# A change to a kernel

A Trainium2 kernel in raw Bass for eight cores. Each change is traced through the code before it is run; then its result is given, and at the end why.

## The inputs

From the reference program:

~~~python
D_MODEL = 2048
BATCH = 8
SEQ = 2048
DEPTH = 4
CHUNK = 64
QBLK = 128
EPS = 1e-6
A_HEADS = 8
A_NOPE = 128
A_ROPE = 64
A_VDIM = 128
A_QLORA = 512
A_KVLORA = 256
ROPE_THETA = 10000.0
B_HEADS = 8
B_HDIM = 128
B_PREV = 8
B_BAND = (B_PREV + 1) * CHUNK
REL_CLIP = 128
SG_WIDTH = D_MODEL
SG_GROUPS = 8
SG_LEN = 128
A_WIDTH = A_HEADS * A_VDIM
B_WIDTH = B_HEADS * B_HDIM
AB_WIDTH = A_WIDTH + B_WIDTH
AB_IN = A_QLORA + A_KVLORA + A_ROPE + 3 * B_WIDTH + AB_WIDTH
N_EVEN = (DEPTH + 1) // 2
N_ODD = DEPTH // 2
kernel_name = "hybrid_mla_bandattn_gmlp_sandwich_adaln"
def setup_inputs(seed: int = 0) -> dict:
    key = jax.random.key(seed)
    ks = jax.random.split(key, 20)
    f32 = jnp.float32
    nrm = lambda k, shp, s: jax.random.normal(k, shp, f32) * s
    return {
        "x": nrm(ks[0], (BATCH, SEQ, D_MODEL), 1.0),
        "c": nrm(ks[1], (BATCH, D_MODEL), 1.0),
        "w_mod": nrm(ks[2], (DEPTH, D_MODEL, 3 * D_MODEL), 0.5 * D_MODEL ** -0.5),
        "b_mod": nrm(ks[3], (DEPTH, 3 * D_MODEL), 0.01),
        "g_pre": 1.0 + nrm(ks[4], (DEPTH, D_MODEL), 0.05),
        "g_post": 1.0 + nrm(ks[5], (DEPTH, D_MODEL), 0.05),
        "ab_w_in": nrm(ks[6], (N_EVEN, D_MODEL, AB_IN), D_MODEL ** -0.5),
        "a_g_q": 1.0 + nrm(ks[7], (N_EVEN, A_QLORA), 0.05),
        "a_w_uq": nrm(ks[8], (N_EVEN, A_QLORA, A_HEADS * (A_NOPE + A_ROPE)), A_QLORA ** -0.5),
        "a_g_kv": 1.0 + nrm(ks[9], (N_EVEN, A_KVLORA), 0.05),
        "a_w_ukv": nrm(ks[10], (N_EVEN, A_KVLORA, A_HEADS * (A_NOPE + A_VDIM)), A_KVLORA ** -0.5),
        "b_rel_bias": nrm(ks[11], (N_EVEN, B_HEADS, 2 * REL_CLIP + 1), 0.5),
        "ab_w_out": nrm(ks[12], (N_EVEN, AB_WIDTH, D_MODEL), AB_WIDTH ** -0.5),
        "sg_w_in": nrm(ks[13], (N_ODD, D_MODEL, 3 * SG_WIDTH), D_MODEL ** -0.5),
        "sg_ln_g": 1.0 + nrm(ks[14], (N_ODD, SG_WIDTH), 0.05),
        "sg_ln_b": nrm(ks[15], (N_ODD, SG_WIDTH), 0.01),
        "sg_w_s": nrm(ks[16], (N_ODD, SG_GROUPS, SG_LEN, SG_LEN), 0.5 * SG_LEN ** -0.5),
        "sg_b_s": 1.0 + nrm(ks[17], (N_ODD, SG_GROUPS, SG_LEN), 0.05),
        "sg_w_out": nrm(ks[18], (N_ODD, SG_WIDTH, D_MODEL), SG_WIDTH ** -0.5),
    }
~~~

## The kernel

This version passes the check below. Parts that the changes do not touch are left out, as marked.

~~~python
import numpy as np
from contextlib import ExitStack
import concourse.bass as bass
import concourse.mybir as mybir
from concourse.bass_utils import run_bass_kernel_spmd
F32 = mybir.dt.float32
BF16 = mybir.dt.bfloat16
AF = mybir.ActivationFunctionType
ALU = mybir.AluOpType
AX = mybir.AxisListType
S = 2048
D = 2048
# ... lines 13 to 20 left out
        self.first = tables["first"]
        self.values = tables.setdefault("sem_" + name, {})
    def up(self, key, by=1):
        self.n += by
        self.values[key] = self.n
        return by
    def also(self, key):
        self.values[key] = self.n
# ... lines 29 to 34 left out
    def wait_ge(self, sema, key, less=0):
        v = sema.at(key) - less
        if v > self.seen.get(sema.name, 0):
            self.seen[sema.name] = v
            self.e.wait_ge(sema.h, v)
# ... lines 40 to 43 left out
        self.first = tables["first"]
        self.sema = sema
        self.held = {}
    def put(self, b, key):
        old = self.held.get(b)
        self.held[b] = key
        self.of[key] = b
        if old is None or self.first:
            return self.sema["mm"], "start"
        return self.sema[self.out[old]], ("out", old)
    def at(self, key):
        return self.of.get(key, 0) if self.first else self.of[key]
    def taken(self, key, sema):
        self.out[key] = sema.name
        sema.also(("out", key))
# ... lines 59 to 61 left out
    def put(self, buf, key):
        old = self.held.get(buf)
        self.held[buf] = key
        return "start" if old is None else ("done", old)
# ... lines 66 to 85 left out
IN_SLABS = (("bq0", "bq", 0, 832), ("bq1", "bq", 4, 1344), ("bk0", "bk", 0, 1856), ("bk1", "bk", 4, 2368),
# ... lines 87 to 102 left out
def odd_final(stage, k):
    j, s = divmod(k - MOD_FROM, MOD_EVERY)
# ... lines 105 to 107 left out
CARRIED = {1: 13, 3: 14, 4: 15}
VALUE_UNITS = [(t, cg) for t in range(15) for cg in range(4)] + [(15, cg) for cg in (2, 3, 0, 1)]
# ... lines 110 to 167 stand in the diff
        return nc.dram_tensor(name, list(shape), dt, kind="ExternalInput").ap()
    def dscr(name, shape, dt):
# ... lines 170 to 201 left out
    QR = dscr("QR", [8, 128, S], BF16)
# ... lines 203 to 207 left out
    GT = dscr("GT", [S, D], BF16)
# ... lines 209 to 211 left out
    with es:
        def sb(name, shape, dt):
            return es.enter_context(nc.sbuf_tensor(name, list(shape), dt))
        A = sb("A", [128, 16 * 2048], BF16)
        A3 = A[:].rearrange("p (k t) -> p k t", t=2048)
        AR = sb("AR", [128, 142 * 512], BF16)
# ... lines 218 to 224 left out
        identb = sb("identb", [128, 128], BF16)
# ... lines 226 to 230 left out
        crep_t = sb("crep_t", [128, 16], F32)
        first_t = AR[:, 72400:72496].bitcast(F32)
        ccol_t = AR[:, 72496:72528].bitcast(F32)
        mcol = sb("mcol", [128, 32], F32)
        lng_t = sb("lng_t", [128, 32], F32)
        lnb_t = sb("lnb_t", [128, 32], F32)
# ... lines 237 to 243 stand in the diff
            return H(i).bitcast(F32)
        def Fs(j):
# ... lines 246 to 250 left out
        mrows = AR[0:32, 72400:72656].bitcast(F32)
        ident32 = AR[0:32, 72336:72400].bitcast(F32)
# ... lines 253 to 262 stand in the diff
        def vst(s):
            return AR[:, 65536 + 516 * s:65536 + 516 * s + 516].rearrange("p (h c) -> p h c", c=129)
        def mblock(stage, i):
            if stage < 0:
                return A[:, 4096 * (i % 7):4096 * (i % 7) + 4096].bitcast(F32)
            return AR[:, 32768 + 4096 * (i % 3):32768 + 4096 * (i % 3) + 4096].bitcast(F32)
        def macc(stage):
            return A[:, 7 * 4096:8 * 4096].bitcast(F32) if stage < 0 else AR[:, 45056:49152].bitcast(F32)
# ... lines 271 to 302 stand in the diff
            return r // 3
        Ev = Fs(4).rearrange("p (c i) -> p c i", i=128)
# ... lines 305 to 310 left out
        UB = [AR[:, 70656:72704], HB[0], HB[1]]
# ... lines 312 to 314 left out
        def sema(name):
            semas[name] = Sema(es, nc, name, tables)
            return semas[name]
        mm = sema("mm")
        mm.values["start"] = 0
        act_done = sema("act_done")
        dve_done = sema("dve_done")
        pool_done = sema("pool_done")
        ld_const = sema("ld_const")
        ld_ident = sema("ld_ident")
        ld_col = sema("ld_col")
        ld_w = [sema("ld_w%d" % i) for i in range(4)]
        ld_mod = [sema("ld_mod%d" % i) for i in range(7)]
        ld_blk = [sema("ld_blk%d" % i) for i in range(3)]
        ld_cst = [sema("ld_cst%d" % i) for i in range(2)]
        st_v = [sema("st_v%d" % i) for i in range(4)]
        ld_v = {2: sema("ld_v2"), 3: sema("ld_v3")}
        st_row = sema("st_row")
        ld_rep = sema("ld_rep")
        ld_x = [sema("ld_x%d" % i) for i in range(3)]
# ... lines 335 to 346 stand in the diff
            return ld_blk[i % 3] if stage % 2 == 1 and stage > 0 else ld_mod[i % mring(stage)]
        def eslot(key):
            name, l, i = key
            return FM_AT.get((name, i), i % 4)
# ... lines 351 to 360 left out
        def pe_program(e):
# ... lines 362 to 375 left out
            def transposes(n, t):
                pe.wait_ge(dve_done, ("h", n, t))
                for q in range(2):
                    pe.wait_ge(*banks.put(6 + q, ("tr", n, t, q)))
                    tp = bank(6 + q).bitcast(BF16)
# ... lines 381 to 383 left out
                    ins.then_inc(mm.h, mm.up(("tr", n, t, q)))
# ... lines 385 to 487 left out
            def even_projection(l):
# ... lines 489 to 496 left out
                for name, h in HEAD_ORDER:
# ... lines 498 to 500 left out
                    elif name == "va":
                        b0 = nfm()
                        for i in range(4 * h, 4 * h + 4):
# ... lines 504 to 506 left out
                            pe.wait_ge(*banks.put(b, key))
                            for kc in range(2):
                                ins = e.matmul(bank(b), cn[:, 4 + kc, t * 128:(t + 1) * 128], wkv4[:, kc, 4 * half:4 * half + 4, 128:256],
                                               start=kc == 0, stop=kc == 1)
                            ins.then_inc(mm.h, mm.up(key))
                        if h == 7:
                            mm.also(("done", w))
                    else:
                        c0 = 0 if name == "qn" else 128
# ... lines 516 to 520 left out
                for s in range(40):
                    name, fam, blk0, c0 = IN_SLABS[s // 4]
# ... lines 523 to 530 left out
                    else:
                        for t in range(4 * (s % 4), 4 * (s % 4) + 4):
                            b = nb()
                            key = (fam, l, 16 * blk0 + t)
                            pe.wait_ge(*banks.put(b, key))
                            for kc in range(16):
                                ins = e.matmul(bank(b), A3[:, kc, t * 128:(t + 1) * 128], wv[:, kc, :], start=kc == 0, stop=kc == 15)
# ... lines 538 to 572 stand in the diff
                                fresh = opened.get(ob) != (p, g)
                                if fresh:
                                    pe.wait_ge(*banks.put(ob, ("ob", l, p, g, ob)))
                                    opened[ob] = (p, g)
                                c = qt * 128 - c0
                                ins = e.matmul(regions(ob)[:, r % 3, :], pt(it)[:, h, c:c + 128], hv(p)[:, kt, h, :],
                                               start=fresh, stop=kt == 4 * g + qt, skip_group_check=True)
# ... lines 580 to 595 stand in the diff
                k = 0
                for fc in range(16):
                    cg, cb = fc // 4, fc % 4
                    for kind, tg in fc_units(fc):
# ... lines 600 to 606 left out
                        pe.wait_ge(*banks.put(b, key))
                        for kc in range(16):
                            ins = e.matmul(bank(b), wv[:, kc, cb * 128:(cb + 1) * 128], A3[:, kc, tg * 512:(tg + 1) * 512],
                                           start=kc == 0, stop=kc == 15)
                        ins.then_inc(mm.h, mm.up(key))
# ... lines 612 to 623 left out
            def spatial_turn(l):
                pe.wait_ge(dve_done, ("wsmask", l))
                for half in range(2):
                    b = b6()
                    key = ("wsT", l, half)
                    pe.wait_ge(*banks.put(b, key))
                    for j in range(4):
                        ins = e.matmul(bank(b)[:, j * 128:(j + 1) * 128], wsb[:, half * 4 + j, :], identb[:], start=True, stop=True)
                    ins.then_inc(mm.h, mm.up(key))
                pe.wait_ge(ld_bs, l)
                for half in range(2):
                    b = b6()
                    key = ("bsr", l, half)
                    pe.wait_ge(*banks.put(b, key))
# ... lines 638 to 688 left out
        def act_program(e):
# ... lines 690 to 771 left out
            def even_projection(l):
# ... lines 773 to 800 left out
                for i in range(64):
# ... lines 802 to 804 left out
                    act.wait_ge(st_e[s], key, less=16)
                    e.activation(out=H(12 + s)[:, 0:512], in_=bank(banks.at(key)), func=AF.Silu
                                 ).then_inc(act_done.h, act_done.up(("e", key)))
                    banks.taken(key, act_done)
            def take_values(key):
                if not on_dve(key, key[2]):
                    s = eslot(key)
                    act.wait_ge(mm, key)
                    act.wait_ge(dve_done, ("vones", key[1]))
                    act.wait_ge(st_v[s], key, less=16)
                    e.activation(out=vst(s)[:, :, 0:128], in_=bank(banks.at(key)).rearrange("p (h c) -> p h c", c=128), func=AF.Copy
# ... lines 816 to 835 stand in the diff
                k = 0
                for fc in range(16):
                    for kind, tg in fc_units(fc):
                        if kind == "g":
# ... lines 840 to 843 left out
                            elif k == 4:
# ... lines 845 to 851 left out
            def odd_values(l):
                for t in range(16):
# ... lines 854 to 862 left out
                    for cg in range(4):
                        key = ("v", l, t, cg)
                        e.activation(out=H(14 + t % 2)[:, cg * 512:(cg + 1) * 512], in_=bank(banks.at(key)), func=AF.Identity,
                                     bias=bn[:, c + 28:c + 29], scale=bn[:, c + 27:c + 28]
# ... lines 867 to 878 left out
        def dve_program(e):
# ... lines 880 to 1052 left out
            def even_projection(l):
# ... lines 1054 to 1100 left out
                for s in range(40):
                    name, fam, blk0, c0 = IN_SLABS[s // 4]
                    if even_final(l, s) is not None:
# ... lines 1104 to 1106 left out
                    elif fam == "bv":
                        for t in range(4 * (s % 4), 4 * (s % 4) + 4):
# ... lines 1109 to 1158 stand in the diff
                                      bank(3).bitcast(BF16).rearrange("p (h q) -> p h q", q=512)
                                      ).then_inc(dve_done.h, dve_done.up(("y", l, p, g)))
                        banks.taken(key, dve_done)
            def odd_projection(l):
# ... lines 1163 to 1177 left out
                def between(k):
# ... lines 1179 to 1194 left out
                    if k == 9:
                        dve.wait_ge(dve_done, ("bsr", l, 1))
                        dve.wait_ge(st_x[1], (l - 1, 13))
                        for half in range(2):
                            key = ("wss", l, half)
                            dve.wait_ge(mm, key)
                            for fc2 in range(8 * half, 8 * half + 8):
                                g = fc2 // 2
                                e.scalar_tensor_tensor(Ev[:, fc2, :], bank(banks.at(key))[:, (g % 4) * 128:(g % 4 + 1) * 128],
                                                       lnb_t[:, i * 16 + fc2:i * 16 + fc2 + 1], bsr[:, g * 128:(g + 1) * 128],
                                                       ALU.mult, ALU.add).then_inc(dve_done.h, dve_done.up(("Ev", l)))
# ... lines 1206 to 1270 left out
        def pool_program(e):
            pool = Engine(e)
            slabs = Slabs()
            def slab(key):
                kind, l = key[0], key[1]
                i = l // 2
                b = SLAB[key]
                pool.wait_ge(mm, slabs.put(b, key))
                def load(src, nkc, ncols, width=None):
                    view = WB[b][:, 0:nkc * (width or ncols)].rearrange("p (k c) -> p k c", c=width or ncols)
                    e.dma_start(out=view[:, :, 0:ncols], in_=src.rearrange("(k p) c -> p k c", p=128)
                                ).then_inc(ld_w[b].h, ld_w[b].up(key, 16))
                if kind == "q":
                    load(ab_w_in[i][:, 0:512], 16, 512)
                elif kind == "kv":
                    load(ab_w_in[i][:, 512:832], 16, 320, 384)
                elif kind == "ukv":
                    load(a_w_ukv[i], 2, 2048)
                elif kind == "uq":
                    wq4 = WB[b].rearrange("p (k h c) -> p k h c", k=4, c=256)
                    for kc in range(4):
                        e.dma_start(out=wq4[:, kc, :, 0:192], in_=a_w_uq[i, kc * 128:(kc + 1) * 128, :].rearrange("p (h c) -> p h c", c=192)
                                    ).then_inc(ld_w[b].h, ld_w[b].up(key, 16))
                elif kind == "out":
                    cg = key[2]
                    load((ab_w_out if l % 2 == 0 else sg_w_out)[i][:, cg * 512:(cg + 1) * 512], 16, 512)
                elif kind in ("u", "g", "v"):
                    c0 = {"u": 0, "v": 2048, "g": 4096}[kind] + key[2] * 512
                    load(sg_w_in[i][:, c0:c0 + 512], 16, 512)
                else:
                    c0 = [col for name, fam, blk0, col in IN_SLABS if name == kind][0]
                    load(ab_w_in[i][:, c0:c0 + 512], 16, 512)
# ... lines 1303 to 1330 left out
            def even_projection(l):
# ... lines 1332 to 1336 left out
                pool.wait_ge(mm, ("done", ("uq", l)))
                for i in range(3):
                    mod_block(l, i)
                slab((IN_SLABS[3][0], l))
                for s in range(-1, 40):
                    for i in even_slot(l, s + 1):
                        if i >= 3:
                            mod_block(l, i)
# ... lines 1345 to 1391 stand in the diff
                pool.wait_ge(st_x[2], (l - 1, 14))
                e.dma_start(out=wsb, in_=sg_w_s[l // 2].rearrange("g i j -> i g j")).then_inc(ld_ws.h, ld_ws.up(l, 16))
                later = {15: [("u", l, 2), ("g", l, 2)], 31: [("u", l, 3), ("g", l, 3)], 47: [("v", l, 0), ("v", l, 1)]}
                for k in range(64):
                    for key in later.get(k, ()):
                        slab(key)
# ... lines 1398 to 1407 left out
            def spatial(l, n, q):
# ... lines 1409 to 1411 left out
                e.tensor_tensor(A3[:, 4 * q:4 * q + 4, n * 128:(n + 1) * 128], tmp, ugb(n)[:, 4 * q:4 * q + 4, :], ALU.mult
                                ).then_inc(pool_done.h, pool_done.up(("sp", l, n, q)))
            e.dma_start(out=identb[:], in_=ident_d[:, :]).then_inc(ld_ident.h, ld_ident.up(0, 16))
# ... lines 1415 to 1430 left out
        def sp_program(e):
# ... lines 1432 to 1472 left out
            def store_fm(key):
                s = eslot(key)
                if key[0] != "qn":
                    sp.wait_ge(dve_done, ("e", key + (3 if key[0] == "qr" else 2,)))
                if key[0] != "qr":
                    sp.wait_ge(act_done, ("e", key + (3,)))
                e.dma_start(out=FM_DST[key[0]][key[2]], in_=H(12 + s)).then_inc(st_e[s].h, st_e[s].up(key, 16))
            def store_values(key, dst, t, half):
                s = eslot(key)
                done = dve_done if on_dve(key, key[2]) else act_done
                sp.wait_ge(done, ("e", key))
                c = AR[:, 65536 + 516 * s:65536 + 516 * s + 516]
                e.dma_start(out=dst[t * 128:(t + 1) * 128, half * 516:(half + 1) * 516], in_=c).then_inc(st_v[s].h, st_v[s].up(key, 16))
            def even_projection(l):
# ... lines 1487 to 1501 left out
                for s in range(40):
                    name, fam, blk0, c0 = IN_SLABS[s // 4]
# ... lines 1504 to 1507 left out
                    for t in range(4 * (s % 4), 4 * (s % 4) + 4):
                        if fam == "bv":
                            store_values(("bv", l, 16 * blk0 + t), BV, t, blk0)
                        elif fam == "gt":
                            key = ("gt", l, 16 * blk0 + t)
                            k = eslot(key)
# ... lines 1514 to 1577 stand in the diff
                    sp.wait_ge(mm, ("ytr", l, 7, 3))
                    load_x(l, 2)
                else:
# ... lines 1581 to 1584 left out
                    sp.wait_ge(pool_done, ("sp", l, 15, 3))
# ... lines 1586 to 1598 left out
            def load_ug(l, n):
                if n >= 2:
                    sp.wait_ge(pool_done, ("sp", l, n - 2, 3))
# ... lines 1602 to 1701 left out
    first = np.concatenate([col(b0[2048:4096]), col(b0[0:2048]), col(np.asarray(inputs["g_pre"], dtype=f)[0])], axis=1)
# ... lines 1703 to 1732 left out
~~~

## The check

Each version is built for the chip and then run in the instruction-level simulator with its race detector on. The run must end, and the outputs must be finite and agree with the reference within bounds. A version can fail by a data race, a semaphore race, a deadlock, NaN or inf, wrong values, a read of memory that it has not written, or a refusal by the build. The simulator fills memory that was never written with NaN and refuses most reads of bytes that still belong to an earlier tile. The race detector takes semaphore waits and drains, with what follows from them, as order. Queue order serves between TensorE's matmuls and transposes, except in the row-tile case below; on another engine it does not order a compute instruction's write after an earlier compute instruction's read, whatever the distance. It also counts as data races, when nothing orders them, two engines on one PSUM bank and 32-partition quadrant, reads included; two matmuls from different row tiles of one tiling mode into one bank and quadrant; and two Pool instructions in which different Q7 cores both read or both write the same 16 partitions, the cores being counted from each operand's start partition. A wait on an engine's compute instruction covers its earlier compute instructions. Most reads of SBUF or PSUM bytes last written under another tensor's name are refused, padding included.

## Change 1, to the kernel above

~~~diff
--- before.py
+++ after.py
@@ -110,58 +110,59 @@
 def fc_units(fc):
     return [(k, tg) for tg in range(4) for k in ("u", "g")]
 def attn_items():
+    def merged(first, second):
+        out = first[:3]
+        rest = first[3:]
+        given = 0
+        for j, it in enumerate(rest):
+            upto = (j + 1) * len(second) // len(rest)
+            out += second[given:upto] + [it]
+            given = upto
+        return out
     items = []
-    for p in range(8):
+    for p in range(4):
         for g in range(4):
-            tiles = []
-            if p < 4:
-                for kt in range(4 * g + 4):
-                    c0 = 0 if kt < 4 * g else (kt - 4 * g) * 128
-                    tiles.append((p, g, kt, c0, 512 - c0, 8 if kt >= 4 * g else -1))
-            else:
-                for u in range(8):
-                    if 4 * g - 4 + u >= 0:
-                        c0 = 0 if u < 4 else 128 * (u - 4)
-                        tiles.append((p, g, 4 * g - 4 + u, c0, 128 * (u + 1) if u < 4 else 512 - c0, u))
-            for k, tile in enumerate(tiles):
-                items.append(tile + (k == len(tiles) - 1, k == len(tiles) - 1 and g == 3))
+            full, band = [], []
+            for kt in range(4 * g + 4):
+                c0 = 0 if kt < 4 * g else (kt - 4 * g) * 128
+                full.append((p, g, kt, c0, 512 - c0, 8 if kt >= 4 * g else -1, kt == 4 * g + 3))
+            for u in range(8):
+                if 4 * g - 4 + u >= 0:
+                    c0 = 0 if u < 4 else 128 * (u - 4)
+                    band.append((p + 4, g, 4 * g - 4 + u, c0, 128 * (u + 1) if u < 4 else 512 - c0, u, u == 7))
+            items += merged(full, band)
     return items
 ITEMS = attn_items()
-PAIR_AT = [[it[0] for it in ITEMS].index(p) for p in range(8)]
+ROUND_AT = [[it[0] for it in ITEMS].index(p) for p in range(4)]
 LA = 3
-TURN = 3
-def score_banks():
-    at = []
-    side = 1
-    for p, g, kt, c0, N, u, last, final in ITEMS:
-        if p < 4:
-            side = 1 - side
-            at.append((4 + 2 * side, 2))
-            continue
-        if (g == 0 and u == 4) or u == 0:
-            side = 1 - side
-        a = 4 + 2 * side
-        b = 10 - a
-        if g == 0:
-            at.append({4: (a, 2), 5: (b, 2), 6: (a, 1), 7: (a + 1, 1)}[u])
-        else:
-            at.append({0: (a, 1), 1: (a + 1, 1), 2: (b, 2), 3: (a, 2), 4: (b, 2), 5: (a, 2), 6: (b, 1), 7: (b + 1, 1)}[u])
-            if u == 7:
-                side = 1 - side
-    return at
-SCORE_AT = score_banks()
+FULL_ITEMS = [k for k, it in enumerate(ITEMS) if it[0] < 4]
+FULL_INDEX = {k: n for n, k in enumerate(FULL_ITEMS)}
+ENDS = {k + LA: it[0:2] for k, it in enumerate(ITEMS) if it[0] < 4 and it[6]}
+TURNS = {end + 1: (p, g) for end, (p, g) in ENDS.items()}
+TURNS.update({end + 4: (p + 4, g) for end, (p, g) in ENDS.items()})
+STEPS = max(TURNS) + 1
+def score_at(k):
+    p, g, kt, c0, N, u, last = ITEMS[k]
+    return 4 + 2 * (k % 2), 2 if p < 4 or N > 256 else 1
 def closes(item):
-    kt, g = item[2], item[1]
+    p, g, kt = item[0:3]
     d = kt - 4 * g
-    return d - 1 if d >= 1 else None
-def turned_at(step):
-    j = step - LA - TURN
-    return ITEMS[j][0:2] if 0 <= j < len(ITEMS) and ITEMS[j][6] else None
-STEPS = len(ITEMS) + LA + TURN
-PAIR_BUF = {0: (32768, 36864, 40960, 45056, 49152, None), 1: (0, 61472, 4096, 65568, 8192, None),
-            2: (32768, 36864, 40960, 45056, 49152, None), 3: (0, 61472, 4096, 65568, 8192, None),
-            4: (32768, None, 36864, 40960, 45056, 49184), 5: (0, None, 4096, 65568, 8192, 12320),
-            6: (32768, None, 36864, 40960, 45056, 49184), 7: (61472, None, 24576, 28672, 65568, 70784)}
+    return d - 1 if p < 4 and d >= 1 else None
+def values_at(step):
+    k = step - LA
+    return k if 0 <= k < len(ITEMS) and ITEMS[k][0] < 4 else None
+BAND_ITEM = {(it[0], it[1], it[5]): k for k, it in enumerate(ITEMS) if it[0] >= 4}
+BAND_AT = {0: 0, 1: 256, 2: 768, 3: 1536, 4: 2560, 5: 3584, 6: 4352, 7: 4864}
+def pair_column(p, what):
+    if what == "q":
+        return {0: 45120, 4: 49216}[p]
+    if what == "b":
+        return 16416 if p % 2 == 0 else 70784
+    if p < 4:
+        return {"qr": 0, "k": 4096, "v": 8192}[what] + (0 if p % 2 == 0 else 32800)
+    if p % 2 == 0:
+        return {"k": 12320, "v": 17952}[what]
+    return {5: {"k": 24576, "v": 28672}, 7: {"k": 45120, "v": 49216}}[p][what]
 def program(tables):
     nc = bass.Bass("TRN2", target_bir_lowering=False)
     def din(name, shape, dt=F32):
@@ -237,7 +238,7 @@
         st = sb("st", [128, 50], F32)
         csF = sb("csF", [128, 16], F32)
         est = AR[:, 70656:70720].bitcast(F32)
-        recb = AR[:, 70720:70768].bitcast(F32)
+        recb = AR[:, 72656:72704].bitcast(F32)
         def H(i):
             return SL[i // 2][:, (i % 2) * 2048:(i % 2) * 2048 + 2048]
         def H32(i):
@@ -253,10 +254,10 @@
         def wview(key, nkc, ncols):
             return WB[SLAB[key]][:, 0:nkc * ncols].rearrange("p (k c) -> p k c", c=ncols)
         cn = AR[:, 32768:32768 + 6 * 2048].rearrange("p (k t) -> p k t", t=2048)
-        KR = AR[:, 53280:55328]
+        KR = AR[:, 53344:55392]
         CS = Fs(4)
         def tq(t):
-            return AR[:, 55328 + 896 * (t % 2):55328 + 896 * (t % 2) + 896]
+            return AR[:, 55392 + 896 * (t % 2):55392 + 896 * (t % 2) + 896]
         def cst(t):
             return AR[:, 69632 + 256 * (t % 2):69632 + 256 * (t % 2) + 256].bitcast(F32)
         rot = AR[:, 70144:70400].bitcast(F32)
@@ -271,32 +272,36 @@
         def mring(stage):
             return 7 if stage < 0 else 3
         def pair(p, what, n=4096):
-            c = PAIR_BUF[p][("q", "qr", "k", "g", "v", "b").index(what)]
+            c = pair_column(p, what)
             return AR[:, c:c + n]
         def hq(p):
-            return pair(p, "q").rearrange("p (h t) -> p h t", t=2048)
+            if p % 4 == 0:
+                return pair(p, "q").rearrange("p (h t) -> p h t", t=2048)
+            return A3[:, 2 * p:2 * p + 2, :]
         def hqr(p):
             return pair(p, "qr").rearrange("p (h t) -> p h t", t=2048)
         def hk(p):
             return pair(p, "k").rearrange("p (h t) -> p h t", t=2048)
         def hv(p):
             return pair(p, "v", 4128).rearrange("p (t h c) -> p t h c", h=2, c=129)
-        def hg(p):
-            return pair(p, "g").rearrange("p (t h c) -> p t h c", h=2, c=128)
+        def hg(p, g):
+            c = 61536 + 2048 * (g % 2) + 1024 * (p // 4)
+            return AR[:, c:c + 1024].rearrange("p (t h c) -> p t h c", h=2, c=128)
         def bt(p):
             return pair(p, "b", 1536).bitcast(F32).rearrange("p (h c) -> p h c", c=384)
-        def pt(it):
-            c = 55328 + 1024 * (it % 4)
+        def pt(k):
+            p, g, kt, c0, N, u, last = ITEMS[k]
+            if p >= 4:
+                c = 65632 + BAND_AT[u]
+                return AR[:, c:c + 2 * N].rearrange("p (h q) -> p h q", q=N)
+            c = 55392 + 1024 * (FULL_INDEX[k] % 4)
             return AR[:, c:c + 1024].rearrange("p (h q) -> p h q", q=512)
-        def ytok(g):
-            c = 59424 + 1024 * (g % 2)
+        def ytok(p):
+            c = 59488 + 1024 * (p // 4)
             return AR[:, c:c + 1024].rearrange("p (t h c) -> p t h c", h=2, c=128)
-        def sbank(it):
-            b, n = SCORE_AT[it]
+        def sbank(k):
+            b, n = score_at(k)
             return PS[:, 512 * b:512 * (b + n)].rearrange("p (h q) -> p h q", h=2)
-        def ynf(p):
-            c = 30208 if p < 4 else 53280
-            return AR[:, c:c + 2048].bitcast(F32).rearrange("p (r c) -> p r c", c=128)
         def regions(ob):
             return bank(ob)[:, 0:387].rearrange("p (r c) -> p r c", c=129)
         def obank(r):
@@ -335,12 +340,15 @@
         st_x = [sema("st_x%d" % i) for i in range(3)]
         ld_cs = sema("ld_cs")
         st_e = [sema("st_e%d" % i) for i in range(4)]
-        ld_pair = [{n: sema("ld_%s%d" % (n, p)) for n in ("q", "qr", "k", "v", "g", "b")} for p in range(2)]
+        ld_pair = [{n: sema("ld_pair_%s%d" % (n, p)) for n in ("q", "qr", "k", "v", "b")} for p in range(4)]
+        ld_gate = [sema("ld_gate%d" % i) for i in range(2)]
         ld_ws = sema("ld_ws")
         ld_bs = sema("ld_bs")
         st_ug = [sema("st_ug%d" % i) for i in range(3)]
         ld_ug = [sema("ld_ug%d" % i) for i in range(2)]
         banks = Banks(tables, semas)
+        def pair_in(p, what):
+            return ld_pair[p % 2 + 2 * (p // 4)][what]
         def w_sema(key):
             return ld_w[SLAB[key]]
         def block_in(stage, i):
@@ -538,35 +546,54 @@
                             ins.then_inc(mm.h, mm.up(key))
                     if s % 4 == 3:
                         mm.also(("done", w))
+            def burst(l, p, g):
+                if g > 0:
+                    pe.wait_ge(pool_done, ("mask", l, BAND_ITEM[p, g, 3]))
+                pe.wait_ge(act_done, ("p", l, BAND_ITEM[p, g, 7]))
+                pe.wait_ge(pair_in(p, "v"), (l, p))
+                for r in range(8):
+                    qt, h = divmod(r, 2)
+                    ob = obank(r)
+                    us = [u for u in range(qt, qt + 5) if 4 * g - 4 + u >= 0]
+                    if r % 3 == 0:
+                        pe.wait_ge(*banks.put(ob, ("ob", l, p, g, ob)))
+                    for u in us:
+                        k = BAND_ITEM[p, g, u]
+                        c = 128 * qt - ITEMS[k][3]
+                        ins = e.matmul(regions(ob)[:, r % 3, :], pt(k)[:, h, c:c + 128], hv(p)[:, 4 * g - 4 + u, h, :],
+                                       start=r % 3 == 0 and u == us[0], stop=u == us[-1], skip_group_check=True)
+                    if r in (2, 5, 7):
+                        ins.then_inc(mm.h, mm.up(("obd", l, p, g, ob)))
+                mm.also(("burst", l, p, g))
             def attention(l):
                 opened = {}
                 for step in range(STEPS):
                     if step < len(ITEMS):
-                        p, g, kt, c0, N, u, last, final = ITEMS[step]
+                        p, g, kt, c0, N, u, last = ITEMS[step]
                         q0 = g * 512 + c0
-                        for k in range(SCORE_AT[step][1]):
-                            pe.wait_ge(*banks.put(SCORE_AT[step][0] + k, ("s", l, step, k)))
-                        ld = ld_pair[p % 2]
-                        pe.wait_ge(ld["q"], (l, p))
-                        pe.wait_ge(ld["k"], (l, p))
+                        b, n = score_at(step)
+                        for k in range(n):
+                            pe.wait_ge(*banks.put(b + k, ("s", l, step, k)))
+                        pe.wait_ge(pair_in(p, "q"), (l, p))
+                        pe.wait_ge(pair_in(p, "k"), (l, p))
                         for h in range(2):
                             ins = e.matmul(sbank(step)[:, h, 0:N], hk(p)[:, h, kt * 128:(kt + 1) * 128], hq(p)[:, h, q0:q0 + N],
                                            start=True, stop=p >= 4)
                         if p < 4:
-                            pe.wait_ge(ld["qr"], (l, p))
+                            pe.wait_ge(pair_in(p, "qr"), (l, p))
                             for h in range(2):
                                 ins = e.matmul(sbank(step)[:, h, 0:N], KR[:, kt * 128:(kt + 1) * 128], hqr(p)[:, h, q0:q0 + N],
                                                start=False, stop=True)
                         ins.then_inc(mm.h, mm.up(("s", l, step)))
-                    if LA <= step < len(ITEMS) + LA:
-                        it = step - LA
-                        p, g, kt, c0, N, u, last, final = ITEMS[it]
-                        if u == 8 or 0 <= u < 4:
+                    it = values_at(step)
+                    if it is not None:
+                        p, g, kt, c0, N, u, last = ITEMS[it]
+                        if u == 8:
                             pe.wait_ge(pool_done, ("mask", l, it))
                         else:
                             pe.wait_ge(act_done, ("p", l, it))
-                        pe.wait_ge(ld_pair[p % 2]["v"], (l, p))
-                        for qt in range(c0 // 128, (c0 + N) // 128):
+                        pe.wait_ge(pair_in(p, "v"), (l, p))
+                        for qt in range(c0 // 128, 4):
                             for h in range(2):
                                 r = 2 * qt + h
                                 ob = obank(r)
@@ -580,16 +607,17 @@
                         ins.then_inc(mm.h, mm.up(("pv", l, it)))
                         if closes(ITEMS[it]) is not None:
                             mm.also(("obd", l, p, g, closes(ITEMS[it])))
-                        if final:
-                            mm.also(("pair", l, p))
-                    if turned_at(step) is not None:
-                        p, g = turned_at(step)
-                        pe.wait_ge(pool_done, ("yg", l, p, g, 2))
+                    if step in ENDS:
+                        p, g = ENDS[step]
+                        burst(l, p + 4, g)
+                    if step in TURNS:
+                        p, g = TURNS[step]
+                        pe.wait_ge(dve_done, ("yg", l, p, g, 2))
                         pe.wait_ge(*banks.put(3, ("ytr", l, p, g)))
                         tp = bank(3).bitcast(BF16)
                         for h in range(2):
                             for qt in range(4):
-                                ins = e.transpose(tp[:, (4 * h + qt) * 128:(4 * h + qt + 1) * 128], ytok(g)[:, qt, h, :], identb[:])
+                                ins = e.transpose(tp[:, (4 * h + qt) * 128:(4 * h + qt + 1) * 128], ytok(p)[:, qt, h, :], identb[:])
                         ins.then_inc(mm.h, mm.up(("ytr", l, p, g)))
             def odd_projection(l):
                 tick = 0
@@ -816,20 +844,28 @@
                                  ).then_inc(act_done.h, act_done.up(("e", key)))
                     banks.taken(key, act_done)
             def attention(l):
-                for it, (p, g, kt, c0, N, u, last, final) in enumerate(ITEMS):
-                    if it == 1:
-                        act.wait_ge(st_e[0], ("gt", l, 60))
-                    elif it == 3:
-                        act.wait_ge(st_e[1], ("gt", l, 61))
+                for it, (p, g, kt, c0, N, u, last) in enumerate(ITEMS):
                     scale = (192.0 ** -0.5) if p < 4 else (128.0 ** -0.5)
                     act.wait_ge(mm, ("s", l, it))
-                    if u in (3, 4, 5, 6, 7):
-                        act.wait_ge(dve_done, ("bias", l, it))
-                    if it >= 4:
-                        act.wait_ge(mm, ("pv", l, it - 4))
+                    if p < 4:
+                        n = FULL_INDEX[it]
+                        if n >= 4:
+                            act.wait_ge(mm, ("pv", l, FULL_ITEMS[n - 4]))
+                        elif n == 1:
+                            act.wait_ge(st_e[0], ("gt", l, 60))
+                        elif n == 3:
+                            act.wait_ge(st_e[1], ("gt", l, 61))
+                    else:
+                        if u >= 3:
+                            act.wait_ge(dve_done, ("bias", l, it))
+                        if p > 4 or g > 0:
+                            act.wait_ge(mm, ("burst", l) + ((p, g - 1) if g > 0 else (p - 1, 3)))
+                        elif u == 4:
+                            for i in range(28, 32):
+                                act.wait_ge(st_v[eslot(("bv", l, i))], ("bv", l, i))
                     e.activation(out=pt(it)[:, :, 0:N], in_=sbank(it)[:, :, 0:N], func=AF.Exp, scale=scale
                                  ).then_inc(act_done.h, act_done.up(("p", l, it)))
-                    for k in range(SCORE_AT[it][1]):
+                    for k in range(score_at(it)[1]):
                         banks.taken(("s", l, it, k), act_done)
             def odd_projection(l):
                 tick = 0
@@ -1109,50 +1145,53 @@
                             take_values(("bv", l, 16 * blk0 + t))
                     for i in even_slot(l, s):
                         mod_step(l, i)
+            def closed(l, p, g, ob):
+                n = 3 if ob < 2 else 2
+                c = 12 * (p // 4) + 4 * ob
+                dve.wait_ge(mm, ("obd", l, p, g, ob))
+                e.reciprocal(recb[:, c:c + n].unsqueeze(2), regions(ob)[:, 0:n, 128:129]
+                             ).then_inc(dve_done.h, dve_done.up(("yrec", l, p, g, ob)))
+                dve.wait_ge(dve_done, ("yrec", l, p, g, ob))
+                dve.wait_ge(ld_gate[g % 2], (l, p, g))
+                if g > 0:
+                    dve.wait_ge(mm, ("ytr", l, p, g - 1))
+                elif p % 4 > 0:
+                    dve.wait_ge(mm, ("ytr", l, p - 1, 3))
+                else:
+                    dve.wait_ge(st_e[1], ("gt", l, 61))
+                    dve.wait_ge(st_e[2], ("gt", l, 62))
+                for k in range(n):
+                    qt, h = divmod(3 * ob + k, 2)
+                    e.scalar_tensor_tensor(ytok(p)[:, qt, h, :], regions(ob)[:, k, 0:128], recb[:, c + k:c + k + 1],
+                                           hg(p, g)[:, qt, h, :], ALU.mult, ALU.mult
+                                           ).then_inc(dve_done.h, dve_done.up(("yg", l, p, g, ob)))
+                banks.taken(("ob", l, p, g, ob), dve_done)
             def attention(l):
                 for step in range(STEPS):
-                    p2 = ITEMS[min(step + 4, len(ITEMS) - 1)][0]
-                    if p2 >= 4 and PAIR_AT[p2] == step + 4:
-                        dve.wait_ge(ld_pair[p2 % 2]["b"], (l, p2))
+                    if step in ROUND_AT:
+                        p = 4 + ROUND_AT.index(step)
+                        dve.wait_ge(pair_in(p, "b"), (l, p))
                         for h in range(2):
-                            c = l // 2 * 8 + 2 * (p2 - 4) + h
-                            e.tensor_scalar(bt(p2)[:, h, :], bt(p2)[:, h, :], crep_t[:, c:c + 1], 128.0 ** 0.5, ALU.subtract, ALU.mult
-                                            ).then_inc(dve_done.h, dve_done.up(("bt", l, p2)))
+                            c = l // 2 * 8 + 2 * (p - 4) + h
+                            e.tensor_scalar(bt(p)[:, h, :], bt(p)[:, h, :], crep_t[:, c:c + 1], 128.0 ** 0.5, ALU.subtract, ALU.mult
+                                            ).then_inc(dve_done.h, dve_done.up(("bt", l, p)))
                     if step < len(ITEMS):
-                        p, g, kt, c0, N, u, last, final = ITEMS[step]
-                        if 3 <= u < 8:
+                        p, g, kt, c0, N, u, last = ITEMS[step]
+                        if p >= 4 and u >= 3:
                             nb_, b0 = (min(256, N), 0) if u >= 4 else (128, 256)
                             dve.wait_ge(mm, ("s", l, step))
                             dve.wait_ge(dve_done, ("bt", l, p))
                             e.tensor_tensor(sbank(step)[:, :, 0:nb_], sbank(step)[:, :, 0:nb_], bt(p)[:, :, b0:b0 + nb_], ALU.add
                                             ).then_inc(dve_done.h, dve_done.up(("bias", l, step)))
-                            if final:
-                                dve_done.also(("biases", l, p))
-                    if LA <= step < len(ITEMS) + LA:
-                        item = ITEMS[step - LA]
-                        p, g = item[0:2]
-                        ob = closes(item)
-                        if ob is not None:
-                            n = 3 if ob < 2 else 2
-                            c = 12 * (g % 2) + 4 * ob
-                            dve.wait_ge(mm, ("obd", l, p, g, ob))
-                            e.reciprocal(recb[:, c:c + n].unsqueeze(2), regions(ob)[:, 0:n, 128:129]
-                                         ).then_inc(dve_done.h, dve_done.up(("yrec", l, p, g, ob)))
-                            dve.wait_ge(dve_done, ("yrec", l, p, g, ob))
-                            if g >= 1:
-                                dve.wait_ge(pool_done, ("yg", l, p, g - 1, ob))
-                            elif p > 0:
-                                dve.wait_ge(pool_done, ("yg", l, p - 1, 3, ob))
-                            else:
-                                dve.wait_ge(mm, ("done", ("gt3", l)))
-                            if p == 4 and g == 0:
-                                dve.wait_ge(mm, ("pair", l, 3))
-                            e.tensor_tensor(ynf(p)[:, 3 * ob:3 * ob + n, :], regions(ob)[:, 0:n, 0:128],
-                                            recb[:, c:c + n].unsqueeze(2).broadcast_to([128, n, 128]), ALU.mult
-                                            ).then_inc(dve_done.h, dve_done.up(("yn", l, p, g, ob)))
-                            banks.taken(("ob", l, p, g, ob), dve_done)
-                    if turned_at(step) is not None:
-                        p, g = turned_at(step)
+                    it = values_at(step)
+                    if it is not None and closes(ITEMS[it]) is not None:
+                        closed(l, ITEMS[it][0], ITEMS[it][1], closes(ITEMS[it]))
+                    if step in ENDS:
+                        p, g = ENDS[step]
+                        for ob in range(3):
+                            closed(l, p + 4, g, ob)
+                    if step in TURNS:
+                        p, g = TURNS[step]
                         key = ("ytr", l, p, g)
                         dve.wait_ge(mm, key)
                         e.tensor_copy(A3[:, 2 * p:2 * p + 2, g * 512:(g + 1) * 512],
@@ -1345,47 +1384,17 @@
                     if s % 4 == 2 and s // 4 + 4 < 10:
                         slab((IN_SLABS[s // 4 + 4][0], l))
             def attention(l):
-                slab(("out", l, 0))
-                prev = None
-                for step in range(len(ITEMS) + LA):
-                    if step < len(ITEMS):
-                        p, g, kt, c0, N, u, last, final = ITEMS[step]
-                        if (u == 8 or 0 <= u < 4) and prev is not None:
-                            pool.wait_ge(pool_done, prev)
-                            prev = None
-                        if u == 8:
-                            pool.wait_ge(act_done, ("p", l, step))
-                            e.memset(pt(step)[64:128, :, 0:64], 0.0).then_inc(pool_done.h, pool_done.up(("mask", l, step)))
-                            mask = ("mask", l, step)
-                        elif 0 <= u < 4:
-                            pool.wait_ge(act_done, ("p", l, step))
-                            e.memset(pt(step)[0:64, :, N - 64:N], 0.0).then_inc(pool_done.h, pool_done.up(("mask", l, step)))
-                            mask = ("mask", l, step)
-                        if p == 7 and g == 0 and last:
-                            pool.wait_ge(mm, ("pair", l, 5))
-                            slab(("out", l, 1))
-                            slab(("out", l, 2))
-                    if step >= LA and closes(ITEMS[step - LA]) is not None:
-                        p, g = ITEMS[step - LA][0:2]
-                        ob = closes(ITEMS[step - LA])
-                        r0, r1 = 3 * ob, min(3 * ob + 3, 8)
-                        prev = ("yg", l, p, g, ob)
-                        pool.wait_ge(pool_done, mask)
-                        if p == 0 and g == 0:
-                            pool.wait_ge(st_e[1], ("gt", l, 61))
-                            pool.wait_ge(st_e[2], ("gt", l, 62))
-                        pool.wait_ge(dve_done, ("yn", l, p, g, ob))
-                        pool.wait_ge(ld_pair[p % 2]["g"], (l, p))
-                        if g >= 2:
-                            pool.wait_ge(mm, ("ytr", l, p, g - 2))
-                        elif p > 0:
-                            pool.wait_ge(mm, ("ytr", l, p - 1, g + 2))
-                        e.tensor_tensor(ytok(g).rearrange("p t h c -> p (t h) c")[:, r0:r1, :], ynf(p)[:, r0:r1, :],
-                                        hg(p).rearrange("p t h c -> p (t h) c")[:, 8 * g + r0:8 * g + r1, :], ALU.mult
-                                        ).then_inc(pool_done.h, pool_done.up(("yg", l, p, g, ob)))
-                pool.wait_ge(mm, ("pair", l, 7))
-                pool.wait_ge(pool_done, ("yg", l, 7, 3, 2))
-                slab(("out", l, 3))
+                for step, (p, g, kt, c0, N, u, last) in enumerate(ITEMS):
+                    if u == 8:
+                        pool.wait_ge(act_done, ("p", l, step))
+                        e.memset(pt(step)[64:128, :, 0:64], 0.0).then_inc(pool_done.h, pool_done.up(("mask", l, step)))
+                    elif 0 <= u < 4:
+                        pool.wait_ge(act_done, ("p", l, step))
+                        e.memset(pt(step)[0:64, :, N - 64:N], 0.0).then_inc(pool_done.h, pool_done.up(("mask", l, step)))
+                    cg, rest = divmod(step - ROUND_AT[3] - 5, 4)
+                    if rest == 0 and 0 <= cg < 4:
+                        pool.wait_ge(mm, ("burst", l, 6, 3))
+                        slab(("out", l, cg))
             def odd_projection(l):
                 pool.wait_ge(dve_done, ("h", l - 1, 14))
                 pool.wait_ge(act_done, ("x2", l - 1, 14))
@@ -1514,64 +1523,74 @@
                             sp.wait_ge(act_done, ("e", key))
                             e.dma_start(out=GT[t * 128:(t + 1) * 128, blk0 * 512:(blk0 + 1) * 512], in_=H(12 + k)[:, 0:512]
                                         ).then_inc(st_e[k].h, st_e[k].up(key, 16))
-                    if s == 35:
+                    if s == 36:
                         pair_loads(l, 0)
-                pair_loads(l, 1)
+                        pair_loads(l, 4)
             def stored(key):
                 sem_ = st_v if key[0] in ("va", "bv") else st_e
                 sp.wait_ge(sem_[eslot(key)], key)
             def pair_loads(l, p):
-                ld = ld_pair[p % 2]
                 h = 2 * p if p < 4 else 2 * p - 8
                 names = ("qn", "kn", "va") if p < 4 else ("bq", "bk", "bv")
                 src_q, src_k, src_v = (QN, KN, VA) if p < 4 else (BQ, BK, BV)
-                if p >= 2:
-                    sp.wait_ge(mm, ("pair", l, p - 2))
-                    sp.wait_ge(pool_done, ("yg", l, p - 2, 3, 2))
-                elif p == 0:
+                if p == 0:
                     sp.wait_ge(st_row, MODS[l][-1])
                     sp.wait_ge(mm, ("done", ("uq", l)))
                     sp.wait_ge(dve_done, ("e", ("qr", l, 7, 3)))
-                else:
                     sp.wait_ge(mm, ("done", ("gt2", l)))
-                if p == 7:
+                elif p == 1:
                     sp.wait_ge(mm, ("done", ("gt3", l)))
+                elif p < 4:
+                    sp.wait_ge(mm, ("burst", l, p + 2, 3))
                 if p >= 4:
                     e.dma_start(out=bt(p)[:, :, 0:256], in_=tb4[l // 2, h:h + 2].rearrange("h p c -> p h c")
-                                ).then_inc(ld["b"].h, ld["b"].up((l, p), 16))
+                                ).then_inc(pair_in(p, "b").h, pair_in(p, "b").up((l, p), 16))
                     e.dma_start(out=bt(p)[:, :, 256:384], in_=tb3[l // 2, h:h + 2].rearrange("h p c -> p h c")
-                                ).then_inc(ld["b"].h, ld["b"].up((l, p), 16))
+                                ).then_inc(pair_in(p, "b").h, pair_in(p, "b").up((l, p), 16))
                 for i in range(2):
                     stored((names[0], l, h + i))
                     stored((names[1], l, h + i))
-                e.dma_start(out=hq(p), in_=src_q[h:h + 2].rearrange("h p t -> p h t")).then_inc(ld["q"].h, ld["q"].up((l, p), 16))
-                e.dma_start(out=hk(p), in_=src_k[h:h + 2].rearrange("h p t -> p h t")).then_inc(ld["k"].h, ld["k"].up((l, p), 16))
+                e.dma_start(out=hq(p), in_=src_q[h:h + 2].rearrange("h p t -> p h t")
+                            ).then_inc(pair_in(p, "q").h, pair_in(p, "q").up((l, p), 16))
+                e.dma_start(out=hk(p), in_=src_k[h:h + 2].rearrange("h p t -> p h t")
+                            ).then_inc(pair_in(p, "k").h, pair_in(p, "k").up((l, p), 16))
+                if p < 4:
+                    for i in range(2):
+                        stored(("qr", l, h + i))
+                    e.dma_start(out=hqr(p), in_=QR[h:h + 2].rearrange("h p t -> p h t")
+                                ).then_inc(pair_in(p, "qr").h, pair_in(p, "qr").up((l, p), 16))
                 for i in range(28, 32):
                     stored((names[2], l, i))
                 e.dma_start(out=hv(p).rearrange("p t h c -> p t (h c)"), in_=src_v[:, h * 129:h * 129 + 258].rearrange("(t p) c -> p t c", p=128)
-                            ).then_inc(ld["v"].h, ld["v"].up((l, p), 16))
-                if p < 4:
-                    for i in range(2):
-                        stored(("qr", l, h + i))
-                    if p == 1:
-                        for i in range(60, 64):
-                            stored(("gt", l, i))
-                        for i in range(28, 32):
-                            stored(("bv", l, i))
-                    e.dma_start(out=hqr(p), in_=QR[h:h + 2].rearrange("h p t -> p h t")).then_inc(ld["qr"].h, ld["qr"].up((l, p), 16))
-                for i in range(4):
-                    stored(("gt", l, 16 * (p // 2) + 12 + i))
-                e.dma_start(out=hg(p).rearrange("p t h c -> p t (h c)"), in_=GT[:, p * 256:(p + 1) * 256].rearrange("(t p) c -> p t c", p=128)
-                            ).then_inc(ld["g"].h, ld["g"].up((l, p), 16))
+                            ).then_inc(pair_in(p, "v").h, pair_in(p, "v").up((l, p), 16))
+            def gates(l, n):
+                p, g = divmod(n, 4)
+                if n >= 2:
+                    p2, g2 = divmod(n - 2, 4)
+                    sp.wait_ge(dve_done, ("yg", l, p2 + 4, g2, 2))
+                for k in (p, p + 4):
+                    e.dma_start(out=hg(k, g).rearrange("p t h c -> p t (h c)"),
+                                in_=GT[g * 512:(g + 1) * 512, k * 256:(k + 1) * 256].rearrange("(t p) c -> p t c", p=128)
+                                ).then_inc(ld_gate[g % 2].h, ld_gate[g % 2].up((l, k, g), 16))
             def attention(l):
-                for p in range(2, 8):
-                    pair_loads(l, p)
+                for i in range(60, 64):
+                    stored(("gt", l, i))
+                for i in range(28, 32):
+                    stored(("bv", l, i))
+                gates(l, 0)
+                gates(l, 1)
+                pair_loads(l, 1)
+                pair_loads(l, 5)
+                for n in range(2, 16):
+                    gates(l, n)
+                    if n in (5, 9):
+                        pair_loads(l, n // 4 + 1)
+                        pair_loads(l, n // 4 + 5)
             def out_stage(l):
                 if l + 1 < DEPTH:
                     columns(l + 1)
                 if l % 2 == 0:
-                    sp.wait_ge(mm, ("pair", l, 6))
-                    sp.wait_ge(pool_done, ("yg", l, 6, 3, 2))
+                    sp.wait_ge(mm, ("burst", l, 7, 3))
                     gate_row(l)
                     load_x(l, 0)
                     load_x(l, 1)
~~~

### Trace

1. Hunks in order.
   - `attn_items` merges full pair p with band pair p+4 into one round. `score_at` uses banks 4-5 and 6-7 by step parity. ENDS, TURNS, BAND_AT and `pair_column` are new.
   - `recb` moves to 72656, KR to 53344 and tq to 55392.
   - `hq` for p not 0 or 4 moves into A3. `hg` becomes a ring of two at 61536, band `pt` sits at 65632 and `ytok` at 59488. `ynf` goes.
   - Semaphores: four `ld_pair` sets and two `ld_gate`.
   - PE gets `burst`, which does all band value matmuls after a group.
   - ACT gets new waits before Exp.
   - DVE's `closed` normalises and gates; Pool keeps only masks and the out slabs.
   - SP issues pair loads at s == 36, and `gates` and the rest in `attention`.

2. Item order. For p=0, g=0, `full` has 4 items and `band` 4, so `merged` gives F F F B B B B F. For g=1 there are 8 full and 8 band items: F F F, then five fulls each preceded by 1 or 2 bands. The last item is always full. ENDS is therefore the last full's index + 3, after every band score of the group. For g=0 that index is 7, so ENDS holds 10, with TURNS at 11 and 14. The next end is 16 steps later, so no TURNS key collides.

3. Space in AR (72704 columns). Even full: 0-12320. Even band: k 12320-16416, b 16416-17952, v 17952-22080. Odd full: 32800-45120. q0 45120-49216, q4 49216-53312, KR 53344-55392, full pt 55392-59488, ytok to 61536, gates to 65632. Band pt: BAND_AT steps 256, 512, 768, 1024, 1024, 768, 512, 256 end at 5120, so 65632-70752. Odd b 70784-72320, `mrows` ends at 72656, recb 72656-72704. Pair 7 uses 45120-53344 over q0 and q4. Nothing live overlaps.

4. Score banks. A band item with N of 128 or 256 takes one bank, and its view splits 512 columns into two of 256. N of 384 or 512 takes two. `banks.put` covers each bank used, and ACT marks each as taken. Does DVE's bias add collide with ACT's read of that bank? ACT waits `("bias", l, it)` for u >= 3, and items with u < 3 get no bias. Ordered.

5. Can band pt be overwritten before the burst reads it? ACT waits `("burst", l, p, g-1)`, or `(p-1, 3)` for g=0. The burst waits the act key of u=7, which covers earlier Exps, and mask u=3, which covers masks 0-2. For g=0 there are no masks. Pair 4's first item waits the four `bv` stores that share the bytes. The burst's start flag is set once per bank, at r of 0, 3 and 6; the other regions overwrite on cleared bits, as the Trainium skill on PSUM allows for disjoint columns. Closed.

6. q in A3. Pair 1 loads after `mm ("done", ("gt3", l))`, and pair 5 follows on SP, so A's projection input is finished. The y copy for (p, g) writes the columns of group g only, after `ytr`, which PE issues after that group's scores. Later groups read other columns. No hazard.

7. Reuse by loads. Pair 2 waits burst (4,3) and pair 3 waits burst (5,3); both come after the corresponding full values on PE. Pairs 6 and 7 follow on SP. Out slabs wait burst (6,3), issued at ROUND_AT[3]+2, while Pool asks at +5. That burst needs no mask from round 3, so Pool does not block it. Round 3 sits above column 32768, clear of the old even pairs and of pair 5's place at 24576. The slab table itself is not printed.

8. Pool. The removed `prev` and `mask` waits separated full-width `tensor_tensor` work from half-width memsets. Only memsets on partitions 0-63 or 64-127 are left. Both start on Q7 core 0, and they write disjoint partitions. No two cores share one, so the lost waits are not needed here.

9. The gate ring's bytes. `gates(n)` for n >= 2 waits `("yg", l, p2 + 4, g2, 2)` of n-2, the last DVE reader of that slot, and an earlier DVE read is covered too. Gates 0 and 1 follow the gt 60-63 and bv 28-31 stores. The WAR side is closed.

10. The gate ring's counting. SP issues, back to back with no wait between:
    `for k in (p, p + 4): e.dma_start(out=hg(k, g)..., ...).then_inc(ld_gate[g % 2].h, ld_gate[g % 2].up((l, k, g), 16))`.
    For l=0, n=0, key (0,0,0) gets 16 and key (0,4,0) gets 32, both on `ld_gate[0]`. For n=2 the values are 48 and 64, again one semaphore. DVE's full-pair `closed` runs `dve.wait_ge(ld_gate[g % 2], (l, p, g))`, which is a wait for 16, then 48, and so on. Can the second DMA's increments help to reach 16?

11. The Trainium skill on DMA says that a DMA's 16 is a sum of up to 16 independent +1 writes, that completion is not FIFO per issuing engine, and that with two DMAs in flight on one semaphore a wait for the first count can pass before the first has landed. Both loads spread over 128 partitions, so k is 16 on each. Ten increments of the first and six of the second make 16, and DVE then reads `hg(0, 0)` with part of it missing.

12. Does another wait close it? In `closed`, the waits are `obd` (PE), `yrec` (DVE's own), `ytr`, and for p=0, g=0 the `gt` stores. None names either gate load, and the band's wait for 32 comes after the full pair's. PE's path to `obd` waits q, k, qr and v on other semaphores. The b loads also issue two DMAs on one semaphore, but under one key, so the reader waits for the sum; here the keys differ per k. The question stays open at every group: 16 times in each even layer.

13. Deadlock in passing. SP's `gates(5)` waits yg (4,3), whose gates are n=3, loaded earlier. DVE handles full closes, then band closes, while PE turns p at end+1 and p+4 at end+4. Every wait points backwards.

14. Weighing. Space, banks, masks and rings hold on the printed lines. The one fault is the intermediate wait on `ld_gate`, which increments of two unordered DMAs can meet. It is in the program on every schedule and first arises at group 0 of layer 0. The stale read of the gate tile is its consequence, possible rather than certain. The detector is expected to name the wait itself: a semaphore race, ahead of a plain data race.

Verdict before the run: it fails with a semaphore race (chance of passing: 8 in 100).

### Result

The version failed with a semaphore race.

~~~text
SemaphoreRace: DVE (I-32717) waits for semaphore $162 ld_gate0 >= 16, which can be met by SP (I-40103) (incremented it to 16) and also by SP (I-40104) (incremented it to 32): on hardware the wait may pass after either.
~~~

## Trying a fix

Steps 10 to 12 found it. The wait for 16 on `ld_gate0` is that of `closed(l, p, g, ob)` for pair 0, group 0; SP's two increments, to 16 and to 32, are the loads of pairs 0 and 4. The full pair has to wait for the pair-4 key's total, as every group's pair of loads must be awaited together.

~~~diff
--- before.py
+++ after.py
@@ -1153,5 +1153,5 @@
                              ).then_inc(dve_done.h, dve_done.up(("yrec", l, p, g, ob)))
                 dve.wait_ge(dve_done, ("yrec", l, p, g, ob))
-                dve.wait_ge(ld_gate[g % 2], (l, p, g))
+                dve.wait_ge(ld_gate[g % 2], (l, p % 4 + 4, g))
                 if g > 0:
                     dve.wait_ge(mm, ("ytr", l, p, g - 1))
~~~

Each wait now asks for the sum of both loads, 32 first. The next increments on that semaphore come from `gates` two groups later, after SP's wait on `yg`, which DVE signals after this wait. Both loads are issued without a wait between them, so no deadlock is added. What remains is a hidden fault: band `pt` ends at 70752 and covers `est` at 70656, whose users are mostly left out. A pass is more likely than not. Chance of passing: 76 in 100.

The patched version passed the check.

The pass confirms that the awaited total removes the reported race; the patched version was not run on a chip. The patch cures the fault, since DVE reads no gate tile before both loads of its group have landed. It gives up letting the full pair be gated while the band pair's load is still in flight. The forecast's worry over `est` rested on left-out lines; the run reported no fault there. No other printed place needs mending.

## Why change 1 failed

When a wait counts a DMA's increment, another increment that it does not count is safe only when it is ordered after the wait or after the counted increments. The band pair's load is ordered after neither: by the Trainium skill on DMA, a DMA's 16 is up to 16 separate +1 writes, and completion is not FIFO per issuing engine.

Before the change each pair had one gate load on `ld_pair[p % 2]["g"]`, and SP issued the next one there only after `yg` of pair p - 2, which Pool computed after its own wait.

A chip could be harmed too: the skill reports stale reads on trn2 from such sharing. No chip run of this kernel is shown.

The trace in hindsight. Step 10 decided it, by working out the counts on `ld_gate[0]` and finding no wait between the DMAs; step 11 supplied the rule and step 12 excluded another ordering. Recounted, the values 48 and 64 for n = 2 and the 16 groups per even layer hold.

The message settles that the wait itself is reported, not a data race. The patched version differs only in the key of one DVE wait, so for the simulator the pass bears out the space map, banks, `hq` in A3, Pool masks and SP order. The 16 steps that step 2 gives to the next end are those after group 0 of a round. From the last group of one round to the first of the next there are 8, and turns at end + 1 and end + 4 still do not meet. Step 3 did not weigh `est` at 70656 to 70720, which the band `pt` columns up to 70752 cover, and step 7 left the slab table open because it is not printed. The pass settles both for the simulator only.

To carry over. When a change puts two DMAs without a wait between them on one semaphore, check the count that each reader waits for. A wait for the first DMA's count can be met by parts of each, unless the second DMA is ordered after that wait or after the first DMA's completion. Where it is ordered after neither, the reader has to wait for the total after both, or each DMA needs a semaphore of its own.
